# A change to a kernel

A Trainium2 kernel in raw Bass. Each change is traced through the code before it is run; then its result is given, and at the end why.

## The inputs

From the reference program:

~~~python
D_MODEL = 1024
BATCH = 1
SEQ = 512
DEPTH = 1
CHUNK = 64
N_MEM = 256
EPS = 1e-6
A_HEADS = 4
A_QK_DIM = 64
A_V_DIM = 2 * A_QK_DIM
A_WIDTH = A_HEADS * A_V_DIM
Q_BLOCK = 128
REL_BUCKETS = 32
REL_MAX_DIST = 128
B_HEADS = 4
B_K_DIM = 128
B_V_DIM = 128
B_WIDTH = B_HEADS * B_V_DIM
CONV_WIDTH = 4
X_HEADS = 4
X_HEAD_DIM = D_MODEL // X_HEADS
N_EXPERTS = 32
TOP_K = 4
D_FF = 1024
SWIGLU_LIMIT = 7.0
SWIGLU_ALPHA = 1.702
MOE_BLOCK = 128
IN_SPLIT_SIZES = (
    A_HEADS * 2 * A_QK_DIM,
    A_HEADS * 2 * A_QK_DIM,
    A_WIDTH,
    B_HEADS * B_K_DIM,
    B_HEADS * B_K_DIM,
    B_WIDTH,
    B_WIDTH,
    B_HEADS,
    B_HEADS,
    D_MODEL,
    D_MODEL,
)
IN_COLS = 512 + 512 + 512 + 512 + 512 + 512 + 512 + 4 + 4 + 1024 + 1024
kernel_name = "hybrid_diffattn_gdn_moe_block"
~~~

The reference program's inputs, by name, type and shape:

~~~text
x: float32 [1, 512, 1024]
mem: float32 [1, 256, 1024]
g_mix: float32 [1, 1024]
w_in: float32 [1, 1024, 5640]
rel_bias: float32 [32, 4]
lambda_q1: float32 [1, 64]
lambda_k1: float32 [1, 64]
lambda_q2: float32 [1, 64]
lambda_k2: float32 [1, 64]
g_subln: float32 [1, 128]
conv_w: float32 [1, 4, 1536]
a_log: float32 [1, 4]
dt_bias: float32 [1, 4]
g_out_b: float32 [1, 128]
w_up_a: float32 [1, 512, 1024]
w_up_b: float32 [1, 512, 1024]
w_out: float32 [1, 1024, 1024]
g_xattn: float32 [1, 1024]
g_mem: float32 [1, 1024]
w_q_x: float32 [1, 1024, 1024]
w_kv_x: float32 [1, 1024, 2048]
w_o_x: float32 [1, 1024, 1024]
g_moe: float32 [1, 1024]
w_router: float32 [1, 1024, 32]
b_router: float32 [1, 32]
w_mlp1: float32 [1, 32, 1024, 2048]
b_mlp1: float32 [1, 32, 2048]
w_mlp2: float32 [1, 32, 1024, 1024]
b_mlp2: float32 [1, 32, 1024]
g_final: float32 [1024]
~~~

## The kernel

This version passes the check below. Parts that the changes do not touch are left out, as marked.

~~~python
import math
from contextlib import ExitStack
import numpy as np
import concourse.bass as bass
from concourse import mybir
P = 128
F32 = mybir.dt.float32
BF16 = mybir.dt.bfloat16
I32 = mybir.dt.int32
U32 = mybir.dt.uint32
F32R = mybir.dt.float32r
ALU = mybir.AluOpType
ACT = mybir.ActivationFunctionType
AX = mybir.AxisListType
KB = 1024
D = 1024
S = 512
C = S // P
K = D // P
H = 4
MEM = 256
CHUNK = 64
NCH = S // CHUNK
E = 32
TOPK = 4
# ... lines 26 to 29 left out
LAMBDA_INIT = 0.8 - 0.6 * math.exp(0.0)
# ... lines 31 to 34 left out
MAXBLK = E + S * TOPK // P
# ... lines 36 to 42 left out
        half, g, k = u // 4, u % 4 // 2, u % 2 * 4
# ... lines 44 to 50 left out
V_MIX, V_X, V_MEM, V_MOE, V_CONV, V_SUB, V_OUT = 0, 8, 16, 24, 32, 80, 81
# ... lines 52 to 70 left out
        self.order, self.at, self.count = [], {}, {"act": 0, "dve": 0}
    def add(self, name, i, by):
        self.at[name, i] = (len(self.order), by, self.count[by])
        self.order.append((name, i, by, self.count[by]))
        self.count[by] += 1
LEVELS = ((2, C_M2), (4, C_M4), (8, C_M8), (16, C_M16), (32, C_M32))
UNITS = [(qt, h) for qt in range(C) for h in range(H)]
# ... lines 78 to 90 left out
def plan_tiles():
# ... lines 92 to 135 left out
    for kind, i in STEPS:
# ... lines 137 to 143 left out
        else:
            if i > 0:
                t.add("ws", i, "dve")
            t.add("ob", i, "act")
            if i < NCH - 1:
                t.add("st", i, "dve")
    for c in range(C):
        t.add("z", c, "act")
# ... lines 152 to 158 stand in the diff
        t.add("kx", j, "act")
    for i in range(4):
        t.add("vx", i, "act")
    for half in range(2):
        for n, by in (("ga", "act"), ("upa", "dve"), ("gb", "act"), ("upb", "dve")):
            for j in range(4):
                t.add(n, (half, j), by)
    for half in range(2):
# ... lines 167 to 173 stand in the diff
        if h < H:
            for c in range(C):
                t.add("xs", (h, c), "act")
        if h >= 1:
            for m in range(2):
# ... lines 179 to 186 stand in the diff
    t.add("log", 0, "dve")
    t.add("rank", 0, "dve")
    t.add("obl", 0, "dve")
    t.add("tab", 0, "dve")
# ... lines 191 to 193 left out
def weight_blocks():
# ... lines 195 to 197 left out
    for half in range(2):
        b += [("in", GA + 512 * half, ("ga", (half, 3))), ("upa", 512 * half, ("upa", (half, 3))),
              ("in", GB + 512 * half, ("gb", (half, 3))), ("upb", 512 * half, ("upb", (half, 3)))]
    for half in range(2):
        b.append(("out", 512 * half, ("wo", (half, 3))))
    for half in range(2):
        b.append(("qx", 512 * half, ("qx", 4 * half + 3)))
    for half in range(2):
        b.append(("ox", 512 * half, ("wx", (half, C - 1))))
    return b
# ... lines 208 to 213 stand in the diff
    xn_dram = scratch("normed_tokens", [S, D])
    y_dram = scratch("expert_rows", [S * TOPK, D])
    base = 16512
    MOEBUF, XOFF, RING = 7968, 32544, 48992
    def at(name, off, shape, dt=F32):
        return nc.alloc_sbuf_tensor_at(name, [P] + shape, dt, offset=base + off)
# ... lines 220 to 247 left out
    lowb = MOEBUF
# ... lines 249 to 257 left out
    vcol = at("vcol", o + 512, [82])
# ... lines 259 to 274 left out
    R = RING
    hT = at("hT", R, [K, S])
# ... lines 277 to 279 left out
    G0 = R + 40 * KB
    Kk = at("Kk", G0, [C, H, P])
    KBG = at("KBG", G0 + 8 * KB, [C, H, P])
    V = at("V", G0 + 16 * KB, [C, H, P])
    Q = at("Q", G0 + 24 * KB, [C, H, P])
    KT = at("KT", G0 + 32 * KB, [H, S])
    QT = at("QT", G0 + 40 * KB, [H, S])
    QDT = at("QDT", G0 + 48 * KB, [H, S])
    DEC = at("DEC", G0 + 56 * KB, [C, H, P])
# ... lines 289 to 294 stand in the diff
    bias_w = at("bias_w", R + 113 * KB + 64, [H])
    rel_oh = at("rel_oh", R + 114 * KB, [RELW])
    bias_l = at("bias_l", G0 + 32 * KB, [H, RELW])
    al_bc = at("al_bc", R + 119 * KB + 768, [2 * H])
    conv = at("conv", G0 + 56 * KB, [2, 512])
    convs = at("convs", G0 + 60 * KB, [2, 512])
    sqb = at("sqb", G0 + 64 * KB, [C * H, P])
    Dm = at("Dm", G0 + 32 * KB, [C, H, P])
    DmT = at("DmT", G0 + 40 * KB, [C, H, P])
    WT = at("WT", G0 + 8 * KB, [C, H, P])
    Ub = V
    OB = at("OB", G0 + 56 * KB, [C, H, P])
# ... lines 307 to 316 stand in the diff
    HN = at("HN", G0 + 16 * KB, [C, D])
    H2T = at("H2T", R, [K, S])
# ... lines 319 to 330 stand in the diff
    tsum = at("tsum", r0 + 320, [C])
    rk = at("rk", r0 + 384, [C * TOPK])
    osel = at("osel", r0 + 448, [C * TOPK])
    jb = at("jb", r0 + 512, [C * TOPK])
    slot = at("slot", r0 + 576, [C * TOPK])
    blk = at("blk", r0 + 640, [C * TOPK])
    rt1 = at("rt1", r0 + 704, [C * TOPK])
# ... lines 338 to 347 left out
    msums = at("msums", R + 146 * KB, [2 * C + 1, E])
    msum = msums[:, C:2 * C, :]
    hprod = at("hprod", R + 148 * KB, [C * TOPK, E])
    ranks = at("ranks", R + 150 * KB, [C, E])
    slot_hot = at("slot_hot", R + 128 * KB, [C * TOPK, P])
    blk_hot = at("blk_hot", R + 136 * KB, [C * TOPK, MAXBLK])
    oh_f = at("oh_f", R + 152 * KB, [MAXBLK])
# ... lines 355 to 362 stand in the diff
    n_ss, n_rst = tiny("n_ss", [16]), tiny("n_rst", [16])
    a_mx, a_sum, a_rs = tiny("a_mx", [2]), tiny("a_sum", [2]), tiny("a_rs", [2])
    x_mx, x_sum = tiny("x_mx", [8]), tiny("x_sum", [8])
    lam_e, lam = tiny("lam_e", [2]), tiny("lam", [1])
    with ExitStack() as ctx:
        sem = lambda n: ctx.enter_context(nc.semaphore(n))
        bank = [ctx.enter_context(nc.psum_tensor(f"bank{i}", [P, 512], F32)) for i in range(8)]
        filled = sem("psum_filled")
# ... lines 371 to 376 stand in the diff
        normed = sem("normed_rows_ready")
        silu_done = sem("silu_ready")
        g_pre, g_ready, g_cum, g_exp = sem("gate_logit_ready"), sem("softplus_ready"), sem("gate_sums_ready"), sem("gate_exp_ready")
        qn_done, qd_done, kv_done = sem("q_normed"), sem("q_decayed"), sem("k_v_scaled")
        dec_in, dec_exp, L_done = sem("decay_exponent"), sem("decay_ready"), sem("L_ready")
        q_used = sem("masked_L_ready")
        inv_done = sem("inverse_updated")
        s_in, s_exp, s_prob = sem("scores_ready"), sem("score_exp"), sem("probs_ready")
        x_again, mem_ld = sem("ld_x_again"), sem("ld_mem")
        x_max, x_exp, x_prob = sem("x_max_ready"), sem("x_exp_ready"), sem("x_probs_ready")
        xn_out = sem("normed_tokens_out")
        ld_route, ld_gm = sem("ld_router"), sem("ld_g_moe")
        r_step, w_exp = sem("routing_ready"), sem("expert_weight_exp")
        row_order = sem("row_moves_issued")
        pool_step, e_fin = sem("rows_cleared"), sem("expert_row_added")
        ld_b = sem("ld_expert_biases")
        b_ready = sem("bias_parts_ready")
        hot_ready = sem("slot_onehots_ready")
        tab_ready = sem("tables_ready")
        ld_u = [sem(f"ld_unit{u}") for u in range(UNITS_BLK)]
        hi_set, lo_set = sem("unit_high_part_set"), sem("unit_low_part_set")
        used = sem("units_used")
        idx_set, gath, turned = sem("row_numbers_set"), sem("rows_gathered"), sem("rows_turned")
        xgT_h, xgT_set = sem("token_columns_high"), sem("token_columns_set")
        glu_c, sig_c, act_c = sem("glu_ready"), sem("sigmoid_ready"), sem("act_ready")
        actT_p, actT_h, actT_c = sem("act_turned"), sem("act_columns_high"), sem("act_columns_set")
        hid_read, lin_c = sem("hidden_read_out"), sem("linear_ready")
        y_set, scat = sem("y_rows_set"), sem("rows_scattered")
        e_step = sem("expert_vector_step")
        ld_g, fin_sq_s, fin_var, fin_rs, fin_out, out_done = sem("ld_final_gain"), sem("final_squares"), sem("final_variance"), sem("final_rstd"), sem("final_rows"), sem("out_done")
        def wait_filled(eng, name, i):
            eng.wait_ge(filled, TILES.at[name, i][0] + 1)
# ... lines 409 to 414 stand in the diff
            if not (isinstance(value, int) and value <= 0):
                eng.wait_ge(s, value)
        def every_block(eng, body):
            nb = eng.value_load(n_blocks[0:1, 0:1], min_val=E, max_val=MAXBLK - 1)
            body(0)
            with eng.Fori(1, nb) as b:
                body(b)
            return nb
        def bc(ap, m):
            return ap.unsqueeze(2).to_broadcast([ap.shape[0], ap.shape[1], m])
        ld_fin = [sem(f"ld_rows{c}") for c in range(C)]
        block = ctx.enter_context(nc.Block())
        @block.sync
        def _(sp):
# ... lines 429 to 442 left out
            for n, (name, col, _) in enumerate(BLOCKS):
                if n >= NSLOT:
                    wait_filled(sp, *BLOCKS[n - NSLOT][2])
                w = src[name][:, col:col + 512].rearrange("(k p) n -> p k n", p=P)
                sp.dma_start(wslot[n % NSLOT][:, 0:w.shape[1], :], w).then_inc(ld_w[n % NSLOT], 16)
                if n == 2:
# ... lines 449 to 453 left out
                        sp.dma_start(bias_t[:, h, :], line).then_inc(bias_ld, 16)
                    wait_filled(sp, "hT", K - 1)
                    sp.dma_start(X[:, :, :], A["x"].rearrange("(c p) d -> p c d", p=P)).then_inc(x_again, 16)
# ... lines 457 to 463 stand in the diff
            sp.dma_start(aid_in[:, :], A["assign"]).then_inc(ld_route, 16)
            wait_filled(sp, "xo", (H - 1, 1))
            wait_filled(sp, "xp", (H - 1, 1))
            for part in range(3):
                rows = slice(part * E, (part + 1) * E)
                sp.dma_start(b_rows[rows, 0:2 * FF], A["b_mlp1"]).then_inc(ld_b, 16)
                sp.dma_start(b_rows[rows, 2 * FF:], A["b_mlp2"]).then_inc(ld_b, 16)
            sp.dma_start(g_moe_row[:, :], A["g_moe"].to_broadcast([P, D])).then_inc(ld_gm, 16)
            def load_unit(e, b, u):
                w, _, k, col = unit_place(u)
# ... lines 474 to 480 stand in the diff
                load_unit(0, 0, u)
            sp.wait_ge(normed, C + 3 + C + C)
            sp.dma_start(xn_dram.rearrange("(c p) d -> p c d", p=P), HN[:, :, :]).then_inc(xn_out, 16)
            wait_filled(sp, "log", 0)
            for u in (0, 1):
                load_unit(0, 0, u)
# ... lines 487 to 498 left out
            sp.dma_start(g_fin[:, :], A["g_final"].to_broadcast([P, D])).then_inc(ld_g, 16)
# ... lines 500 to 508 left out
        def _(pe):
            def begin(name, i):
                n = TILES.at[name, i][0]
                if n >= 8:
                    wait_read(pe, *TILES.order[n - 8][:2])
                return tile_of(name, i)
            def wslot_of(last):
                n = BLOCK_OF[last]
                pe.wait_ge(ld_w[n % NSLOT], 16 * (n // NSLOT + 1))
                return wslot[n % NSLOT]
            def transposes(name, i, pairs):
                t = begin(name, i)
                for n, src in enumerate(pairs):
                    ins = nc.tensor.transpose(t[0:src.shape[1], n * P:n * P + src.shape[0]], src, ident[0:src.shape[0], 0:src.shape[0]])
                ins.then_inc(filled, 1)
            def product(name, i, terms, cols=512, rows=P):
                t = begin(name, i)
                for n, (a, b) in enumerate(terms):
                    ins = nc.tensor.matmul(t[0:rows, 0:cols], a, b, start=(n == 0), stop=(n == len(terms) - 1))
                ins.then_inc(filled, 1)
            def per_head(name, i, terms):
                t = begin(name, i)
                for h in range(H):
                    ts = terms(h)
# ... lines 533 to 538 stand in the diff
            pe.wait_ge(lam_prod, 1)
            product("lam", 0, [(cst[0:64, 0:P], lam_in[0:64, 4:6])], cols=2)
            pe.wait_ge(ld_misc, 96)
            head_bias = lambda h: bias_w[0:REL, h:h + 1].to_broadcast([REL, P])
            for h in range(H):
                product("bv", h, [(head_bias(h), rel_oh[0:REL, 0:512])])
            per_head("bv", H, lambda h: [(head_bias(h), rel_oh[0:REL, 512:RELW])])
            for k in range(K):
                if k == 0:
                    pe.wait_ge(normed, C)
                transposes("hT", k, [X[:, c, k * P:(k + 1) * P] for c in range(C)])
            wait_read(pe, "hT", K - 1)
# ... lines 551 to 558 left out
            for c in range(C):
                for k in range(K):
                    ins = nc.tensor.matmul(t[:, c * 8:c * 8 + 8], hT[:, k, c * P:(c + 1) * P], w_ab[:, k, :], start=(k == 0), stop=(k == K - 1))
            ins.then_inc(filled, 1)
# ... lines 563 to 576 left out
            nc.tensor.matmul(t[:, 48:64], blk_col(CHUNK), gl, start=True, stop=True).then_inc(filled, 1)
# ... lines 578 to 615 left out
            def scan(n):
                c, lo = n // 2, CHUNK * (n % 2)
# ... lines 618 to 622 left out
                if n > 0:
                    wait_read(pe, "st", n - 1)
                    t = begin("ws", n)
                    for h in range(H):
                        ins = nc.tensor.matmul(t[r, h * P:(h + 1) * P], WT[:, c, h, r], state[:, n % 2, h, :], start=True, stop=True)
                    ins.then_inc(filled, 1)
                    wait_read(pe, "ws", n)
                t = begin("ob", n)
                for h in range(H):
                    if n > 0:
                        nc.tensor.matmul(t[r, h * P:(h + 1) * P], QDT[:, h, c * P + lo:c * P + lo + CHUNK], state[:, n % 2, h, :], start=True, stop=False)
                    ins = nc.tensor.matmul(t[r, h * P:(h + 1) * P], DECT[r, c, h, r], V[r, c, h, :], start=(n == 0), stop=True)
                ins.then_inc(filled, 1)
                if n < NCH - 1:
                    t = begin("st", n)
                    for h in range(H):
                        ins = nc.tensor.matmul(t[:, h * P:(h + 1) * P], Kk[r, c, h, :], V[r, c, h, :], start=True, stop=True)
                    ins.then_inc(filled, 1)
# ... lines 641 to 661 left out
            pe.wait_ge(normed, C + 1)
            for h in range(H):
                transposes("oaT", h, [OA[:, c, h, :] for c in range(C)])
            pe.wait_ge(normed, C + 2)
            for k in range(K):
                transposes("mT", k, [M[:, c, k * P:(k + 1) * P] for c in range(2)])
            pe.wait_ge(normed, C + 3)
# ... lines 669 to 702 stand in the diff
                    for c in range(C):
                        product("xs", (h, c), [(QX[:, 2 * h + m, c * P:(c + 1) * P], KX[:, 2 * h + m, :]) for m in range(2)], cols=MEM)
                if h >= 1:
                    g = h - 1
                    pe.wait_ge(x_prob, C * (g + 1))
                    for m in range(2):
                        transposes("xp", (g, m), [EP[:, g % 2, c, m * P:(m + 1) * P] for c in range(C)])
                    wait_read(pe, "xp", (g, 1))
                    for m in range(2):
# ... lines 712 to 722 stand in the diff
            wait_read(pe, "h3T", K - 1)
            pe.wait_ge(ld_route, 64)
            t = begin("log", 0)
            for c in range(C):
                for k in range(K):
                    ins = nc.tensor.matmul(t[:, c * E:(c + 1) * E], H2T[:, k, c * P:(c + 1) * P], w_r[:, k, :], start=(k == 0), stop=(k == K - 1))
            ins.then_inc(filled, 1)
# ... lines 730 to 732 left out
            for back in range(C + 1):
                ins = nc.tensor.matmul(t[:, 0:(C + 1) * E], cst[:, 0:P] if back else cst[:, P:2 * P],
                                       ms[:, (C - back) * E:(2 * C + 1 - back) * E], start=(back == 0), stop=(back == C))
            ins.then_inc(filled, 1)
# ... lines 737 to 739 left out
            nc.tensor.transpose(t[0:3 * E, P:2 * P], oend[:, :, :].rearrange("p a e -> p (a e)"), ident[:, :]).then_inc(filled, 1)
            t = begin("tab", 0)
            for i in range(C * TOPK):
                if i % TOPK == 0:
                    pe.wait_ge(hot_ready, i // TOPK + 2)
                ins = nc.tensor.matmul(t[:, 0:MAXBLK], slot_hot[:, i, :], blk_hot[:, i, :], start=(i == 0), stop=(i == C * TOPK - 1))
            ins.then_inc(filled, 1)
            pe.wait_ge(r_step, 3)
            product("eid", 0, [(ecol[0:E, :], oh_f[0:E, :])], cols=MAXBLK, rows=1)
            pe.wait_ge(freed["act"], TILES.count["act"])
            pe.wait_ge(freed["dve"], TILES.count["dve"])
            pe.wait_ge(b_ready, 1)
            pe.wait_ge(tab_ready, 4)
            def turn_rows(half):
                for n in range(4):
                    k = half * 4 + n
                    ins = nc.tensor.transpose(bank[5][:, n * P:(n + 1) * P], xg[:, k * P:(k + 1) * P], ident[:, :])
                ins.then_inc(turned, 1)
            def turn_act(b, half):
                pe.wait_ge(act_c, b * 2 + half + 1)
                wait_for(pe, actT_c, b * 2 + half)
                for n in range(4):
                    ins = nc.tensor.transpose(bank[4][:, n * P:(n + 1) * P], e_act[:, n * P:(n + 1) * P], ident[:, :])
                ins.then_inc(actT_p, 1)
# ... lines 764 to 768 left out
            def use_unit(b, u, hi, lo, banks):
                pe.wait_ge(lo_set, b * UNITS_BLK + u + 1)
                _, g, first, _ = unit_place(u)
                t = banks[g]
                for kk in range(4):
                    k = first + kk
                    cols = slice(kk * 512, (kk + 1) * 512)
# ... lines 776 to 778 left out
                    ins = nc.tensor.matmul(t[:, :], hi[:, k, :], wl, start=False, stop=(k == K - 1))
                ins.then_inc(used, 1)
# ... lines 781 to 811 left out
        def _(act):
            n = {}
            def op(ins, s=a_step):
                n[s] = n.get(s, 0) + 1
                ins.then_inc(s, 1)
                act.wait_ge(s, n[s])
            def readout(name, i, dst, func=ACT.Copy, cols=512, rows=slice(0, P), **kw):
                wait_filled(act, name, i)
                op(nc.scalar.activation(dst, tile_of(name, i)[rows, 0:cols], func, **kw), freed["act"])
            def rstd(w):
                k = n.get(rstd_done, 0)
                act.wait_ge(var_done, k + 1)
                op(nc.scalar.activation(n_rst[:, 0:w], n_ss[:, 0:w], ACT.Sqrt), rstd_done)
# ... lines 825 to 830 stand in the diff
            rstd(C)
            wait_read(act, "vec", 0)
            for k in range(K):
                readout("hT", k, hT[:, k, :], scale=vcol[:, V_MIX + k:V_MIX + k + 1])
            for name, dst in (("qa", qaT), ("ka", kaT)):
                for h in range(H):
                    readout(name, h, dst[:, h, :])
            for j in range(13):
# ... lines 839 to 843 left out
                if j >= 1:
                    dst = (Q, Kk, V)[(j - 1) // 4]
# ... lines 846 to 886 left out
            def turn(i):
                qt = UNITS[i][0]
                readout("pT", i, pT[i % 2][:, 0:qt + 1, :].rearrange("p k d -> p (k d)"), cols=(qt + 1) * P)
            def value(i):
                qt, h = UNITS[i]
                readout("oa", i, OA[:, qt, h, :], cols=P)
            def scan(i):
                c, lo = i // 2, CHUNK * (i % 2)
                r = slice(lo, lo + CHUNK)
# ... lines 896 to 932 stand in the diff
                        if c == 0 and h >= 2:
                            wait_filled(act, "xp", (h - 2, 1))
                        act.wait_ge(x_max, h * C + c + 1)
                        wait_filled(act, "xs", (h, c))
                        op(nc.scalar.activation(EP[:, h % 2, c, :], tile_of("xs", (h, c))[:, 0:MEM], ACT.Exp, bias=x_mx[:, h % 2 * 4 + c:h % 2 * 4 + c + 1], scale=X_SCALE,
                                                accum_out=x_sum[:, h % 2 * 4 + c:h % 2 * 4 + c + 1]), freed["act"])
                if h >= 1:
                    g = h - 1
                    for m in range(2):
# ... lines 942 to 947 stand in the diff
            rstd(C)
            for k in range(K):
                readout("h3T", k, H2T[:, k, :])
# ... lines 951 to 954 left out
            act.wait_ge(b_ready, 1)
            def split_unit(b, u):
                act.wait_ge(ld_u[u], b * 16 + 16)
                wait_for(act, used, b * UNITS_BLK + u + 1 - HI_RING)
                nc.scalar.activation(w_hi[:, u % HI_RING, :], w_land[u][:, :], ACT.Copy).then_inc(hi_set, 1)
            def sigmoid(b, half):
                act.wait_ge(glu_c, b * 2 + half + 1)
                wait_for(act, act_c, b * 2 + half)
                nc.scalar.activation(e_sig[:, :], e_glu[:, :], ACT.Sigmoid, scale=ALPHA).then_inc(sig_c, 1)
            def act_high(b, half):
                act.wait_ge(actT_p, b * 2 + half + 1)
                nc.scalar.activation(actT_hi[:, half * 4:half * 4 + 4, :].rearrange("p k d -> p (k d)"), bank[4][:, :], ACT.Copy).then_inc(actT_h, 1)
            def token_high(count, half):
                act.wait_ge(turned, count)
                nc.scalar.activation(xgT_hi[:, half * 4:half * 4 + 4, :].rearrange("p k d -> p (k d)"), bank[5][:, :], ACT.Copy).then_inc(xgT_h, 1)
            def y_out(b):
                act.wait_ge(used, (b + 1) * UNITS_BLK)
                for g in range(2):
                    nc.scalar.activation(yrow[:, g * 512:(g + 1) * 512], bank[6 + g][:, :], ACT.Copy).then_inc(y_set, 1)
# ... lines 974 to 1003 left out
        def _(dve):
            n = {}
            def op(ins, s=v_step):
                n[s] = n.get(s, 0) + 1
                ins.then_inc(s, 1)
                dve.wait_ge(s, n[s])
            def scaled(out_, in_, a, b=None, o1=ALU.mult, o2=None, s=v_step):
                op(nc.vector.tensor_scalar(out_, in_, a, b, o1, o2) if o2 is not None else nc.vector.tensor_scalar(out_, in_, a, None, o1), s)
            def tt(out_, a, b, o_, s=v_step):
                op(nc.vector.tensor_tensor(out_, a, b, o_), s)
# ... lines 1014 to 1045 left out
            for j in range(12):
# ... lines 1047 to 1052 left out
                for back in (1, 2, 3):
                    ins = nc.vector.scalar_tensor_tensor(out=b[:, back:], in0=t[:, 0:S - back], scalar=tap(3 - back), in1=b[:, back:], op0=ALU.mult, op1=ALU.add)
# ... lines 1055 to 1061 left out
            flat = lambda T: T[:, :, :, :].rearrange("p c h d -> p (c h) d")
            fc = lambda T: T[:, :, :].rearrange("p c h -> p (c h)")
            for T, last, sc in ((Q, 3, B_SCALE), (Kk, 7, None)):
                wait_read(dve, "ct", last)
# ... lines 1066 to 1074 left out
            for c in range(C):
                wait_filled(dve, "R", c)
                r = tile_of("R", c)[:, :].rearrange("p (h d) -> p h d", h=H)
# ... lines 1078 to 1097 left out
            for c in range(C):
                t = tile_of("G", c)
                for h in range(H):
                    ins = nc.vector.scalar_tensor_tensor(out=DEC[:, c, h, :], in0=t[:, h * P:(h + 1) * P], scalar=beta[:, c, h:h + 1], in1=DEC[:, c, h, :], op0=ALU.mult, op1=ALU.mult)
# ... lines 1102 to 1147 left out
            def scan(i):
                c, lo = i // 2, CHUNK * (i % 2)
# ... lines 1150 to 1154 left out
                if i < NCH - 1:
# ... lines 1156 to 1158 left out
                    if i == 0:
                        op(nc.vector.tensor_copy(nxt.rearrange("p h d -> p (h d)"), tile_of("st", i)[:, :]), freed["dve"])
                    else:
                        tt(state_d[:, :, :], state[:, i % 2], bc(el, P), ALU.mult)
                        tt(nxt.rearrange("p h d -> p (h d)"), state_d[:, :, :].rearrange("p h d -> p (h d)"), tile_of("st", i)[:, :], ALU.add, freed["dve"])
            for kind, i in STEPS:
                if kind == "score":
# ... lines 1166 to 1206 stand in the diff
                        wait_read(dve, "xs", (h - 2, C - 1))
                    for c in range(C):
                        s = h % 2 * 4 + c
                        wait_filled(dve, "xs", (h, c))
                        op(nc.vector.tensor_reduce(x_mx[:, s:s + 1], tile_of("xs", (h, c))[:, 0:MEM], AX.X, ALU.max))
# ... lines 1212 to 1214 left out
                        wait_read(dve, "xs", (h, c))
                        op(nc.vector.reciprocal(x_sum[:, s:s + 1], x_sum[:, s:s + 1]))
                        scaled(EP[:, h % 2, c, :], EP[:, h % 2, c, :], x_sum[:, s:s + 1], s=x_prob)
# ... lines 1218 to 1224 stand in the diff
            op(nc.vector.tensor_copy(bias_parts[0:E, :], b_hi[0:E, :]))
            tt(b_rows[q, :], b_rows[q, :], b_hi[q, :], ALU.subtract)
            op(nc.vector.tensor_copy(b_mid[q, :], b_rows[q, :]))
# ... lines 1228 to 1236 stand in the diff
            for c in range(C):
                op(nc.vector.scalar_tensor_tensor(out=HN[:, c, :], in0=X[:, c, :], scalar=n_rst[:, c:c + 1], in1=g_moe_row[:, :], op0=ALU.mult, op1=ALU.mult), normed)
            op(nc.vector.memset(msums[:, 0:C, :], 0.0))
# ... lines 1240 to 1288 left out
            for c in range(C):
                part = slice(c * TOPK, (c + 1) * TOPK)
# ... lines 1291 to 1315 left out
            def low_part(b, u):
                dve.wait_ge(hi_set, b * UNITS_BLK + u + 1)
                nc.vector.tensor_tensor(w_lo[u][:, :], w_land[u][:, :], w_hi[:, u % HI_RING, :].bitcast(F32), ALU.subtract).then_inc(lo_set, 1)
# ... lines 1319 to 1331 left out
            def low_columns(lo, hi, t, half, ready, count, done):
                dve.wait_ge(ready, count)
                cols = lambda a: a[:, half * 4:half * 4 + 4, :].rearrange("p k d -> p (k d)")
                nc.vector.tensor_tensor(cols(lo), t[:, :], cols(hi).bitcast(F32), ALU.subtract).then_inc(done, 1)
# ... lines 1336 to 1362 left out
            def variance(c):
                dve.wait_ge(fin_sq_s, c + 1)
                nc.vector.tensor_scalar(fin_ss[:, c:c + 1], fin_ss[:, c:c + 1], 1.0 / D, EPS, ALU.mult, ALU.add).then_inc(e_step, 1)
# ... lines 1366 to 1380 left out
        def _(pool):
            pool.wait_ge(tab_ready, 4)
            pool.wait_ge(b_ready, 1)
# ... lines 1384 to 1433 left out
~~~

## The check

Each version is built for the chip and then run in the instruction-level simulator with its race detector on. The run must end, and the outputs must be finite and agree with the reference within bounds. A version can fail by a data race, a semaphore race, a deadlock, NaN or inf, wrong values, a read of memory that it has not written, or a refusal by the build. The simulator fills memory that was never written with NaN and refuses most reads of bytes that still belong to an earlier tile. The race detector takes semaphore waits and drains, with what follows from them, as order. Queue order serves between TensorE's matmuls and transposes, except in the row-tile case below; on another engine it does not order a compute instruction's write after an earlier compute instruction's read, whatever the distance. It also counts as data races, when nothing orders them, two engines on one PSUM bank and 32-partition quadrant, reads included; two matmuls from different row tiles of one tiling mode into one bank and quadrant; and two Pool instructions in which different Q7 cores both read or both write the same 16 partitions, the cores being counted from each operand's start partition. A wait on an engine's compute instruction covers its earlier compute instructions. Most reads of SBUF or PSUM bytes last written under another tensor's name are refused, padding included.

## Change 1, to the kernel above

~~~diff
--- before.py
+++ after.py
@@ -152,7 +152,7 @@
     for h in range(H):
         t.add("oaT", h, "act")
     for k in range(K):
-        t.add("mT", k, "act")
+        t.add("mT", k, "dve")
     for h in range(H):
         t.add("obT", h, "act")
     for j in range(K):
@@ -167,7 +167,7 @@
         for c in range(C):
             t.add("wo", (half, c), "dve")
     for k in range(K):
-        t.add("h2T", k, "act")
+        t.add("h2T", k, "dve")
     for j in range(K):
         t.add("qx", j, "act")
     for h in range(H + 1):
@@ -179,8 +179,8 @@
                 t.add("xp", (h - 1, m), "act")
             for m in range(2):
                 t.add("xo", (h - 1, m), "dve")
-    for c in range(C):
-        for half in range(2):
+    for half in range(2):
+        for c in range(C):
             t.add("wx", (half, c), "dve")
     for k in range(K):
         t.add("h3T", k, "act")
@@ -208,6 +208,7 @@
 BLOCKS = weight_blocks()
 BLOCK_OF = {last: n for n, (_, _, last) in enumerate(BLOCKS)}
 NSLOT = 2
+SPLIT = [n for n, (_, _, last) in enumerate(BLOCKS) if last[0] in ("kx", "vx", "ga", "gb", "wo", "qx", "wx")]
 def build(nc, A, out):
     scratch = lambda name, shape: nc.dram_tensor(name, shape, F32, kind="Internal").ap()
     bias_dram = scratch("bias_lines", [H, P, RELW])
@@ -289,6 +290,18 @@
     DECT = at("DECT", G0 + 64 * KB, [C, H, P])
     OA = at("OA", R + 112 * KB, [C, H, P])
     OAT = at("OAT", R + 120 * KB, [H, S])
+    tw_hi = [at("tw_hi0", lowb + 8 * KB, [4, 512], F32R), at("tw_hi1", R + 112 * KB, [4, 512], F32R)]
+    wslot_lo = [at(f"wslot_lo{i}", R + (128 + 16 * i) * KB, [K, 512], F32R) for i in range(NSLOT)]
+    hT_hi = [at("hT_hi0", R + 32 * KB, [4, S], F32R), at("hT_hi1", lowb, [4, S], F32R)]
+    hT_lo = at("hT_lo", R, [K, S], F32R)
+    mT_hi = at("mT_hi", G0 + 8 * KB, [K, MEM], F32R)
+    mT_lo = at("mT_lo", G0, [K, MEM], F32R)
+    MT_hi = at("MT_hi", G0, [K, S], F32R)
+    MT_lo = at("MT_lo", R + 16 * KB, [K, S], F32R)
+    H2_hi = at("H2_hi", R, [K, S], F32R)
+    H2_lo = at("H2_lo", G0, [K, S], F32R)
+    OX_hi = at("OX_hi", G0, [K, S], F32R)
+    OX_lo = at("OX_lo", R, [K, S], F32R)
     wslot = [at(f"wslot{i}", R + (128 + 16 * i) * KB, [K, 512]) for i in range(NSLOT)]
     w_ab = at("w_ab", R + 112 * KB, [K, 2 * H])
     lam_in = at("lam_in", R + 113 * KB, [8])
@@ -307,10 +320,9 @@
     Z = at("Z", G0 + 32 * KB, [C, H, P])
     OBT = at("OBT", G0 + 40 * KB, [H, S])
     M = at("M", G0, [2, D])
-    mT = at("mT", G0 + 8 * KB, [K, MEM])
     KX = at("KX", G0 + 48 * KB, [K, MEM])
     VX = at("VX", G0 + 64 * KB, [2, D])
-    MT = at("MT", G0, [K, S])
+    msum_f = at("msum_f", G0 + 60 * KB, [4, 512])
     SG = at("SG", G0 + 16 * KB, [4, 512])
     SG2 = at("SG2", G0 + 24 * KB, [4, 512])
     mtmp = at("mtmp", G0 + 56 * KB, [512])
@@ -319,12 +331,11 @@
     QX = at("QX", R + 16 * KB, [K, S])
     PT = at("PT", R + 32 * KB, [2, 2, 512])
     EP = at("EP", G0 + 56 * KB, [2, C, MEM])
-    OXT = at("OXT", G0, [K, S])
     g_moe_row = at("g_moe_row", R + 108 * KB, [D])
-    w_r = at("w_r", R + 124 * KB, [K, E])
-    b_r = at("b_r", R + 125 * KB, [E])
-    logits = at("logits", R + 125 * KB + 128, [C, E])
-    r0 = R + 125 * KB + 640
+    w_r = at("w_r", lowb + 4 * KB, [K, E])
+    b_r = at("b_r", lowb + 5 * KB, [E])
+    logits = at("logits", lowb + 5 * KB + 128, [C, E])
+    r0 = lowb + 5 * KB + 640
     top8 = at("top8", r0, [C, 8])
     top8i = at("top8i", r0 + 128, [C, 8], U32)
     topf = at("topf", r0 + 256, [C, TOPK])
@@ -355,8 +366,8 @@
     tabf = at("tabf", R + 152 * KB + 256, [MAXBLK])
     tabz = at("tabz", R + 152 * KB + 512, [MAXBLK])
     b_rows = at("b_rows", G0 + 56 * KB, [2 * FF + D])
-    b_hi = at("b_hi", R + 112 * KB, [3 * D], BF16)
-    b_mid = at("b_mid", R + 118 * KB, [3 * D], BF16)
+    b_hi = at("b_hi", R + 72 * KB, [3 * D], BF16)
+    b_mid = at("b_mid", R + 78 * KB, [3 * D], BF16)
     yk = at("yk", RING, [C, TOPK, D])
     g_fin = at("g_fin", RING + 64 * KB, [D])
     fin_sq = at("fin_sq", RING + 68 * KB, [D])
@@ -371,6 +382,9 @@
         freed = {"act": sem("read_out_by_scalar"), "dve": sem("read_out_by_vector")}
         ld_const, ld_x, ld_vec, ld_misc = sem("ld_const"), sem("ld_x"), sem("ld_vec"), sem("ld_misc")
         ld_w = [sem(f"ld_weights{i}") for i in range(NSLOT)]
+        tw_hi_set, tw_lo_set, tw_used = sem("trunk_high_part_set"), sem("trunk_low_part_set"), sem("trunk_half_block_used")
+        h_high, h_low, mT_high, h2_high = sem("h_high_part_set"), sem("h_low_part_set"), sem("mem_high_part_set"), sem("h2_high_part_set")
+        merged_low = sem("merged_parts_set")
         v_step, a_step = sem("vector_step"), sem("scalar_step")
         lam_prod, bline_out, bias_ld = sem("lam_prod"), sem("bias_line_out"), sem("bias_loaded")
         sq_done, var_done, rstd_done = sem("squares_summed"), sem("variance_ready"), sem("rstd_ready")
@@ -409,6 +423,20 @@
         def wait_read(eng, name, i):
             _, by, nth = TILES.at[name, i]
             eng.wait_ge(freed[by], nth + 1)
+        def after(last):
+            return BLOCK_OF[last] + 1
+        def wait_tw_slot(eng, n, part):
+            i = SPLIT.index(n)
+            if i > 0:
+                if part == 0:
+                    eng.wait_ge(tw_used, i)
+                else:
+                    wait_filled(eng, *BLOCKS[SPLIT[i - 1]][2])
+            elif part == 0:
+                wait_filled(eng, "ob", NCH - 1)
+                wait_filled(eng, "oa", len(UNITS) - 1)
+            else:
+                wait_filled(eng, "oaT", H - 1)
         def tile_of(name, i):
             return bank[TILES.at[name, i][0] % 8]
         def wait_for(eng, s, value):
@@ -457,7 +485,7 @@
                 if n == 6:
                     wait_filled(sp, "ob", NCH - 1)
                     sp.dma_start(M[:, :, :], A["mem"].rearrange("(c p) d -> p c d", p=P)).then_inc(mem_ld, 16)
-            wait_filled(sp, "upa", (1, 3))
+            wait_filled(sp, "gb", (1, 3))
             sp.dma_start(w_r[:, :, :], A["w_router"].rearrange("(k p) n -> p k n", p=P)).then_inc(ld_route, 16)
             sp.dma_start(b_r[:, :], A["b_router"].to_broadcast([P, E])).then_inc(ld_route, 16)
             sp.dma_start(ecol[0:E, :], A["ecol"]).then_inc(ld_route, 16)
@@ -474,7 +502,10 @@
                 rows = (A["w_mlp1"], A["w_mlp2"])[w][bass.ds(e, 1)].rearrange("a (k p) n -> p (a k) n", p=P)
                 wait_for(sp, used, b * UNITS_BLK + u + 1 - UNITS_BLK)
                 sp.dma_start(w_land[u][:, :].rearrange("p (k n) -> p k n", k=4), rows[:, k:k + 4, col:col + 512]).then_inc(ld_u[u], 16)
-            for u in (2, 3, 4, 9, 10, 11):
+            for u in (2, 3, 4, 11):
+                load_unit(0, 0, u)
+            sp.wait_ge(b_ready, 1)
+            for u in (9, 10):
                 load_unit(0, 0, u)
             wait_filled(sp, "wx", (1, C - 1))
             for u in (5, 6):
@@ -533,6 +564,25 @@
                     for n, (a, b) in enumerate(ts):
                         ins = nc.tensor.matmul(t[:, h * P:(h + 1) * P], a, b, start=(n == 0), stop=(n == len(ts) - 1))
                 ins.then_inc(filled, 1)
+            def split_product(name, tiles, terms, cols=512):
+                n = BLOCK_OF[name, tiles[-1]]
+                at_ = SPLIT.index(n)
+                ts = [begin(name, i) for i in tiles]
+                for part in range(2):
+                    pe.wait_ge(tw_lo_set, 2 * at_ + part + 1)
+                    for j, i in enumerate(tiles):
+                        for kk in range(4):
+                            k = part * 4 + kk
+                            (a_hi, a_lo), (b_hi_, b_lo_) = terms(i, k, tw_hi[part][:, kk, :], wslot_lo[n % NSLOT][:, k, :])
+                            nc.tensor.matmul(ts[j][:, 0:cols], a_hi, b_hi_, start=(k == 0), stop=False)
+                            nc.tensor.matmul(ts[j][:, 0:cols], a_lo, b_hi_, start=False, stop=False)
+                            ins = nc.tensor.matmul(ts[j][:, 0:cols], a_hi, b_lo_, start=False, stop=(k == K - 1))
+                        if part == 1:
+                            ins.then_inc(filled, 1)
+                        elif j == len(tiles) - 1:
+                            ins.then_inc(tw_used, 1)
+            def h_parts(k, cols=slice(0, S)):
+                return hT_hi[k // 4][:, k % 4, cols], hT_lo[:, k, cols]
             pe.wait_ge(ld_const, 48)
             pe.wait_ge(ld_vec, 16)
             transposes("vec", 0, [vrow[0:82, :]])
@@ -669,34 +719,35 @@
             for h in range(H):
                 transposes("obT", h, [OB[:, c, h, :] for c in range(C)])
             wait_read(pe, "mT", K - 1)
-            for j in range(K):
-                w = wslot_of(("kx", j // 4 * 4 + 3))
-                product("kx", j, [(w[:, k, j % 4 * P:(j % 4 + 1) * P], mT[:, k, :]) for k in range(K)], cols=MEM)
-            for i in range(4):
-                w = wslot_of(("vx", i // 2 * 2 + 1))
-                product("vx", i, [(mT[:, k, i % 2 * P:(i % 2 + 1) * P], w[:, k, :]) for k in range(K)])
+            chunk = lambda a, j: a[:, j % 4 * P:(j % 4 + 1) * P]
+            for g in range(2):
+                split_product("kx", range(4 * g, 4 * g + 4), lambda j, k, hi, lo: ((chunk(hi, j), chunk(lo, j)), (mT_hi[:, k, :], mT_lo[:, k, :])), cols=MEM)
+            for g in range(2):
+                split_product("vx", (2 * g, 2 * g + 1), lambda i, k, hi, lo:
+                              ((mT_hi[:, k, i % 2 * P:(i % 2 + 1) * P], mT_lo[:, k, i % 2 * P:(i % 2 + 1) * P]), (hi, lo)))
+            pe.wait_ge(h_low, 2)
             wait_read(pe, "oaT", H - 1)
             wait_read(pe, "obT", H - 1)
             for half in range(2):
                 for gate, up, src in (("ga", "upa", OAT), ("gb", "upb", OBT)):
-                    w = wslot_of((gate, (half, 3)))
-                    for j in range(4):
-                        product(gate, (half, j), [(w[:, k, j * P:(j + 1) * P], hT[:, k, :]) for k in range(K)])
+                    split_product(gate, [(half, j) for j in range(4)], lambda i, k, hi, lo: ((chunk(hi, i[1]), chunk(lo, i[1])), h_parts(k)))
                     w = wslot_of((up, (half, 3)))
                     for j in range(4):
                         product(up, (half, j), [(w[:, k, j * P:(j + 1) * P], src[:, k, :]) for k in range(H)])
             wait_read(pe, "upb", (1, 3))
+            pe.wait_ge(merged_low, K)
+            def rows_product(name, half, a_hi, a_lo):
+                row_cols = lambda c: slice(c * P, (c + 1) * P)
+                split_product(name, [(half, c) for c in range(C)], lambda i, k, hi, lo:
+                              ((a_hi[:, k, row_cols(i[1])], a_lo[:, k, row_cols(i[1])]), (hi, lo)))
             for half in range(2):
-                w = wslot_of(("wo", (half, 3)))
-                for c in range(C):
-                    product("wo", (half, c), [(MT[:, k, c * P:(c + 1) * P], w[:, k, :]) for k in range(K)])
+                rows_product("wo", half, MT_hi, MT_lo)
             pe.wait_ge(normed, C + 3 + C)
             for k in range(K):
                 transposes("h2T", k, [HN[:, c, k * P:(k + 1) * P] for c in range(C)])
             wait_read(pe, "h2T", K - 1)
-            for j in range(K):
-                w = wslot_of(("qx", j // 4 * 4 + 3))
-                product("qx", j, [(w[:, k, j % 4 * P:(j % 4 + 1) * P], H2T[:, k, :]) for k in range(K)])
+            for g in range(2):
+                split_product("qx", range(4 * g, 4 * g + 4), lambda j, k, hi, lo: ((chunk(hi, j), chunk(lo, j)), (H2_hi[:, k, :], H2_lo[:, k, :])))
             wait_read(pe, "qx", K - 1)
             for h in range(H + 1):
                 if h < H:
@@ -712,11 +763,8 @@
                         j = 2 * g + m
                         product("xo", (g, m), [(VX[:, n, j * P:(j + 1) * P], PT[:, g % 2, n, :]) for n in range(2)])
             wait_read(pe, "xo", (H - 1, 1))
-            w_halves = [wslot_of(("wx", (half, C - 1))) for half in range(2)]
-            for c in range(C):
-                for half in range(2):
-                    w = w_halves[half]
-                    product("wx", (half, c), [(OXT[:, k, c * P:(c + 1) * P], w[:, k, :]) for k in range(K)])
+            for half in range(2):
+                rows_product("wx", half, OX_hi, OX_lo)
             pe.wait_ge(normed, C + 3 + C + C)
             for k in range(K):
                 transposes("h3T", k, [HN[:, c, k * P:(k + 1) * P] for c in range(C)])
@@ -825,6 +873,16 @@
             def squares(src, first, end):
                 for c in range(first, end):
                     op(nc.scalar.activation(HN[:, c, :], src[:, c, :], ACT.Square, accum_out=n_ss[:, c:c + 1]), sq_done)
+            def tw_high(n, part):
+                if n in SPLIT:
+                    wait_tw_slot(act, n, part)
+                    act.wait_ge(ld_w[n % NSLOT], 16 * (n // NSLOT + 1))
+                    op(nc.scalar.activation(tw_hi[part][:, :, :], wslot[n % NSLOT][:, part * 4:part * 4 + 4, :], ACT.Copy), tw_hi_set)
+            def around(last, readouts):
+                tw_high(after(last), 0)
+                readouts()
+                tw_high(after(last), 1)
+            kx0 = BLOCK_OF["kx", 3]
             readout("lam", 0, lam_e[:, :], ACT.Exp, cols=2)
             act.wait_ge(ld_x, 16 * C)
             squares(X, 0, C)
@@ -896,37 +954,50 @@
                 readout("ob", i, OB[r, c].rearrange("p h d -> p (h d)"), rows=r)
             for kind, i in STEPS:
                 {"scan": scan, "score": score, "turn": turn, "value": value}[kind](i)
-            for c in range(C):
-                readout("z", c, Z[:, c].rearrange("p h d -> p (h d)"), ACT.Silu)
+            tw_high(kx0, 0)
             rstd(16)
-            for h in range(H):
-                readout("oaT", h, OAT[:, h, :], scale=vcol[:, V_SUB:V_SUB + 1])
+            rstd(16)
             act.wait_ge(mem_ld, 16)
             for c in range(2):
                 op(nc.scalar.activation(sqb[:, c * 8:c * 8 + 8, :].rearrange("p a b -> p (a b)"), M[:, c, :], ACT.Square, accum_out=n_ss[:, c:c + 1]), sq_done)
             rstd(2)
+            for c in range(C):
+                readout("z", c, Z[:, c].rearrange("p h d -> p (h d)"), ACT.Silu)
+            for half in range(2):
+                op(nc.scalar.activation(hT_hi[half][:, :, :], hT[:, half * 4:half * 4 + 4, :], ACT.Copy), h_high)
+            for h in range(H):
+                readout("oaT", h, OAT[:, h, :], scale=vcol[:, V_SUB:V_SUB + 1])
+            tw_high(kx0, 1)
             for k in range(K):
-                readout("mT", k, mT[:, k, :], cols=MEM, scale=vcol[:, V_MEM + k:V_MEM + k + 1])
-            rstd(16)
+                wait_filled(act, "mT", k)
+                op(nc.scalar.activation(mT_hi[:, k, :], tile_of("mT", k)[:, 0:MEM], ACT.Copy, scale=vcol[:, V_MEM + k:V_MEM + k + 1]), mT_high)
             for h in range(H):
                 readout("obT", h, OBT[:, h, :], scale=vcol[:, V_OUT:V_OUT + 1])
-            for j in range(K):
-                readout("kx", j, KX[:, j, :], cols=MEM)
-            for i in range(4):
-                readout("vx", i, VX[:, i % 2, i // 2 * 512:(i // 2 + 1) * 512])
+            for g in range(2):
+                last = ("kx", 4 * g + 3)
+                around(last, lambda: [readout("kx", j, KX[:, j, :], cols=MEM) for j in range(4 * g, 4 * g + 4)])
+            for g in range(2):
+                around(("vx", 2 * g + 1), lambda: [readout("vx", i, VX[:, i % 2, i // 2 * 512:(i // 2 + 1) * 512]) for i in (2 * g, 2 * g + 1)])
             for half in range(2):
                 for name, up, dst in (("ga", "upa", SG), ("gb", "upb", SG2)):
-                    for j in range(4):
-                        if half:
-                            wait_read(act, up, (0, j))
-                        readout(name, (half, j), dst[:, j, :], ACT.Sigmoid)
+                    def gates():
+                        for j in range(4):
+                            if half:
+                                wait_read(act, up, (0, j))
+                            readout(name, (half, j), dst[:, j, :], ACT.Sigmoid)
+                    around((name, (half, 3)), gates)
+                    around((up, (half, 3)), lambda: None)
+            around(("wo", (0, C - 1)), lambda: wait_read(act, "wo", (0, C - 1)))
+            tw_high(after(("wo", (1, C - 1))), 0)
             wait_read(act, "wo", (1, C - 1))
             squares(X, 0, C)
             rstd(C)
+            tw_high(after(("wo", (1, C - 1))), 1)
             for k in range(K):
-                readout("h2T", k, H2T[:, k, :], scale=vcol[:, V_X + k:V_X + k + 1])
-            for j in range(K):
-                readout("qx", j, QX[:, j, :])
+                wait_filled(act, "h2T", k)
+                op(nc.scalar.activation(H2_hi[:, k, :], tile_of("h2T", k)[:, :], ACT.Copy, scale=vcol[:, V_X + k:V_X + k + 1]), h2_high)
+            for g in range(2):
+                around(("qx", 4 * g + 3), lambda: [readout("qx", j, QX[:, j, :]) for j in range(4 * g, 4 * g + 4)])
             for h in range(H + 1):
                 if h < H:
                     for c in range(C):
@@ -942,6 +1013,7 @@
                         if g >= 2 and m == 0:
                             wait_filled(act, "xo", (g - 2, 1))
                         readout("xp", (g, m), PT[:, g % 2, m, :])
+            around(("wx", (0, C - 1)), lambda: wait_read(act, "wx", (0, C - 1)))
             for c in range(C):
                 wait_read(act, "wx", (1, c))
                 squares(X, c, c + 1)
@@ -1166,41 +1238,84 @@
                     score(i)
                 elif kind == "scan":
                     scan(i)
-            def head_norm(T, extra_scale, z=None):
+            def head_norm(T, extra_scale, s):
                 tt(sqb[:, :, :], flat(T), flat(T), ALU.mult)
                 op(nc.vector.tensor_reduce(n_ss[:, :], sqb[:, :, :], AX.X, ALU.add))
                 inv_var(16, P)
                 if extra_scale != 1.0:
                     scaled(n_rst[:, :], n_rst[:, :], extra_scale)
-                tt(flat(T), flat(T), bc(n_rst[:, :], P), ALU.mult, v_step if z is not None else normed)
-                if z is not None:
-                    tt(flat(T), flat(T), flat(z), ALU.mult, normed)
+                tt(flat(T), flat(T), bc(n_rst[:, :], P), ALU.mult, s)
+            def tw_low(n, part):
+                if n in SPLIT:
+                    dve.wait_ge(tw_hi_set, 2 * SPLIT.index(n) + part + 1)
+                    k = slice(part * 4, part * 4 + 4)
+                    tt(wslot_lo[n % NSLOT][:, k, :], wslot[n % NSLOT][:, k, :], tw_hi[part][:, :, :].bitcast(F32), ALU.subtract, tw_lo_set)
+            def around(last, readouts):
+                tw_low(after(last), 0)
+                readouts()
+                tw_low(after(last), 1)
+            def low_from(name, k, lo, hi, gain, high, cols=S):
+                wait_filled(dve, name, k)
+                dve.wait_ge(high, k + 1)
+                op(nc.vector.scalar_tensor_tensor(out=lo, in0=tile_of(name, k)[:, 0:cols], scalar=gain, in1=hi.bitcast(F32), op0=ALU.mult, op1=ALU.subtract), freed["dve"])
+            kx0 = BLOCK_OF["kx", 3]
             wait_read(dve, "oa", len(UNITS) - 1)
             wait_filled(dve, "ob", NCH - 1)
-            head_norm(OA, 1.0 - LAMBDA_INIT)
+            head_norm(OA, 1.0 - LAMBDA_INIT, normed)
+            wait_read(dve, "ob", NCH - 1)
+            head_norm(OB, 1.0, v_step)
             row_norm(M, M, 2, C + 2)
-            wait_read(dve, "ob", NCH - 1)
+            tw_low(kx0, 0)
             wait_read(dve, "z", C - 1)
-            head_norm(OB, 1.0, Z)
+            tt(flat(OB), flat(OB), flat(Z), ALU.mult, normed)
+            tw_low(kx0, 1)
+            wait_filled(dve, "mT", K - 1)
+            for k in range(K):
+                low_from("mT", k, mT_lo[:, k, :], mT_hi[:, k, :], vcol[:, V_MEM + k:V_MEM + k + 1], mT_high, MEM)
+            for last in (("kx", 3), ("kx", 7)):
+                around(last, lambda: None)
+            dve.wait_ge(h_high, 2)
+            wait_filled(dve, "z", C - 1)
             for half in range(2):
+                k = slice(half * 4, half * 4 + 4)
+                tt(hT_lo[:, k, :], hT[:, k, :], hT_hi[half][:, :, :].bitcast(F32), ALU.subtract, h_low)
+            for last in (("vx", 1), ("vx", 3)):
+                around(last, lambda: None)
+            for half in range(2):
+                around(("ga", (half, 3)), lambda: None)
+                tw_low(after(("upa", (half, 3))), 0)
                 for j in range(4):
                     wait_filled(dve, "upa", (half, j))
                     wait_read(dve, "ga", (half, j))
-                    tt(MT[:, half * 4 + j, :], SG[:, j, :], tile_of("upa", (half, j))[:, :], ALU.mult, freed["dve"])
+                    tt(msum_f[:, j, :], SG[:, j, :], tile_of("upa", (half, j))[:, :], ALU.mult, freed["dve"])
+                tw_low(after(("upa", (half, 3))), 1)
+                around(("gb", (half, 3)), lambda: None)
+                tw_low(after(("upb", (half, 3))), 0)
                 for j in range(4):
+                    k = half * 4 + j
                     wait_filled(dve, "upb", (half, j))
                     wait_read(dve, "gb", (half, j))
-                    tt(mtmp[:, :], SG2[:, j, :], tile_of("upb", (half, j))[:, :], ALU.mult)
-                    tt(MT[:, half * 4 + j, :], MT[:, half * 4 + j, :], mtmp[:, :], ALU.add, freed["dve"])
+                    tt(mtmp[:, :], SG2[:, j, :], tile_of("upb", (half, j))[:, :], ALU.mult, freed["dve"])
+                    tt(msum_f[:, j, :], msum_f[:, j, :], mtmp[:, :], ALU.add)
+                    op(nc.vector.tensor_copy(MT_hi[:, k, :], msum_f[:, j, :]))
+                    tt(MT_lo[:, k, :], msum_f[:, j, :], MT_hi[:, k, :].bitcast(F32), ALU.subtract, merged_low)
+                tw_low(after(("upb", (half, 3))), 1)
             dve.wait_ge(x_again, 16)
             def residual(name, half, c):
                 wait_filled(dve, name, (half, c))
                 xs = X[:, c, half * 512:(half + 1) * 512]
                 tt(xs, xs, tile_of(name, (half, c))[:, :], ALU.add, freed["dve"])
-            for half in range(2):
-                for c in range(C):
-                    residual("wo", half, c)
+            around(("wo", (0, C - 1)), lambda: [residual("wo", 0, c) for c in range(C)])
+            tw_low(after(("wo", (1, C - 1))), 0)
+            for c in range(C):
+                residual("wo", 1, c)
             row_norm(HN, X, C, C + 2 + C)
+            tw_low(after(("wo", (1, C - 1))), 1)
+            wait_filled(dve, "wo", (1, C - 1))
+            for k in range(K):
+                low_from("h2T", k, H2_lo[:, k, :], H2_hi[:, k, :], vcol[:, V_X + k:V_X + k + 1], h2_high)
+            for last in (("qx", 3), ("qx", 7)):
+                around(last, lambda: None)
             for h in range(H + 1):
                 if h < H:
                     if h >= 2:
@@ -1218,7 +1333,9 @@
                 if h >= 1:
                     for m in range(2):
                         wait_filled(dve, "xo", (h - 1, m))
-                        op(nc.vector.tensor_copy(OXT[:, 2 * (h - 1) + m, :], tile_of("xo", (h - 1, m))[:, :]), freed["dve"])
+                        k, t = 2 * (h - 1) + m, tile_of("xo", (h - 1, m))
+                        op(nc.vector.tensor_copy(OX_hi[:, k, :], t[:, :]))
+                        tt(OX_lo[:, k, :], t[:, :], OX_hi[:, k, :].bitcast(F32), ALU.subtract, freed["dve"])
             dve.wait_ge(ld_b, 96)
             q = slice(0, 3 * E)
             op(nc.vector.tensor_copy(b_hi[q, :], b_rows[q, :]))
@@ -1228,9 +1345,9 @@
             op(nc.vector.tensor_copy(bias_parts[E:2 * E, :], b_mid[E:2 * E, :]))
             tt(b_rows[q, :], b_rows[q, :], b_mid[q, :], ALU.subtract)
             op(nc.vector.tensor_copy(bias_parts[2 * E:3 * E, :], b_rows[2 * E:3 * E, :]), b_ready)
-            for c in range(C):
-                for half in range(2):
-                    residual("wx", half, c)
+            around(("wx", (0, C - 1)), lambda: [residual("wx", 0, c) for c in range(C)])
+            for c in range(C):
+                residual("wx", 1, c)
             dve.wait_ge(sq_done, C + 2 + C + C)
             inv_var(C, D)
             dve.wait_ge(ld_gm, 16)
~~~

### Trace

1. The diff, in order.
- `plan_tiles`: `mT` and `h2T` become "dve" tiles; `wx` goes half-major.
- `SPLIT` lists the weight blocks cut into high and low float32r parts.
- New SBUF names: `tw_hi`, `wslot_lo` (over `wslot`), `hT_hi`, `hT_lo` (over `hT`), `mT_hi/lo`, `MT_hi/lo`, `H2_hi/lo`, `OX_hi/lo`, `msum_f`. `mT`, `MT`, `OXT` go. `w_r`, `b_r`, `logits` and the `r0` group, `b_hi` and `b_mid` move.
- New semaphores: `tw_hi_set`, `tw_lo_set`, `tw_used`, `h_high`, `h_low`, `mT_high`, `h2_high`, `merged_low`; helpers `after`, `wait_tw_slot`.
- SP: the router load waits on `gb`; units 9 and 10 wait on `b_ready`.
- PE: `split_product` for kx, vx, ga, gb, wo, qx, wx.
- ACT: `tw_high`, `around`, reordered norms and readouts.
- DVE: `tw_low`, `low_from`, merged rows through `msum_f`, split `OX`.

2. The half-block handshake at kx0. The printed blocks plus seven earlier ones (assumed: part of the list is left out) put kx at 7 and 8, vx at 9 and 10, ga at 11, upa at 12, gb at 13. For i = 0, part 0 waits for `ob` 7 and the last `oa`, part 1 for `oaT` 3. ACT sets `tw_hi_set` to 1, DVE writes `wslot_lo` and sets `tw_lo_set` to 1; PE needs `2*0+0+1` = 1. Part 1 gives 2 and 2. The counts meet.

3. Does the next block's part 0 deadlock? For block 8, ACT waits `tw_used` >= 1, which PE posts on the last tile of part 0 of kx0. PE there needs only `tw_lo_set` 1, `mT` read out and four banks. DVE reaches `mT` after `tw_low(kx0, 1)`, whose `tw_hi_set` 2 ACT sets before its `mT` loop. No cycle.

4. A middle trip, ga to gb. `after(("ga", ..))` is 12, not in `SPLIT`, so both `around`s skip it. `after(upa)` is 13, index 5: ACT waits `tw_used` 5, posted by ga as the fifth split product, then ga filled for part 1. DVE runs `tw_low(13, 0)`, the upa products, `tw_low(13, 1)`. ACT has read out ga by then, so `wait_read(dve, "ga", ..)` is met. The last trip, block 24 around wx half 0, has the same shape.

5. The reordered norms. ACT runs `rstd(16)` twice, squares of `M`, `rstd(2)`; DVE runs OA, OB, M. Could the squares overwrite `n_ss` or `sqb` while OB uses them? ACT's second `rstd` waits for OB's variance, posted after the reduction of `sqb`, and DVE takes `n_rst` only after that. The `normed` order is still OA, M, OB; the body of `row_norm` is left out.

6. In-place names. `hT_lo` covers `hT`: DVE waits `h_high` 2 and `z` 3 filled, after the last printed PE read of `hT`. `mT_lo` covers `M` (G0 to G0+8 KB) and is written after `wait_filled(dve, "mT", K - 1)`. `H2_lo` at G0 covers `MT_hi` and waits for `wo` (1, 3). `OX_lo` at R covers `H2_hi`; its write follows `xo`, which PE issues after qx. Each later reader uses the new name.

7. Low region. `hT_hi1` is at `lowb` to +8 KB, `tw_hi0` from +8 to +16 KB. `w_r` at +4 KB would hit `hT_hi1`, whose last reader is gb (1, 3); SP now waits for exactly that. The placements at lines 249-257 are left out.

8. Now `msum_f = at("msum_f", G0 + 60 * KB, [4, 512])`. Its size per partition is 4 × 512 × 4 = 8192 B, so G0+60 KB to G0+68 KB. Neighbours: `mtmp` is G0+56 to +58 KB, clear. `KX` is G0+48 KB plus 8 × 256 × 4 = 8 KB, ending at +56, clear. `VX = at("VX", G0 + 64 * KB, [2, D])` is 8 KB, G0+64 to +72 KB. The overlap is G0+64 to +68 KB: `msum_f[:, 2:4, :]` lies on all of `VX[:, 0, :]`.

9. Is `VX` live then? ACT writes it in `readout("vx", i, VX[:, i % 2, ..])`, with i = 0 and 2 filling row 0. Those precede the gate readouts on ACT, each confirmed by `op`. DVE's first `tt(msum_f[:, j, :], ..)` waits for `wait_read(dve, "ga", (half, j))`, and that `freed["act"]` count covers the vx readouts. So j = 2 and 3 overwrite `VX` row 0 in both halves, after it was filled.

10. Is `VX` written again? The only printed writer is the vx readout. Its reader is `product("xo", (g, m), [(VX[:, n, j * P:(j + 1) * P], ..) for n in range(2)])`; n = 0, j = 0 reads G0+64 KB to +64.5 KB. Those bytes were last written as `msum_f[:, 2, :]`. The former code merged straight into `MT` at G0 to +16 KB, away from `VX`.

11. Could this show as a race? vx readout to `msum_f` is ordered by `freed["act"]`; `msum_f` to xo by `merged_low` 8, which PE waits for before wo, ahead of xo. So it is an ordered read of another tensor's bytes.

12. Remaining places. `b_hi` and `b_mid` at R+72 to R+84 KB cover `Z` and part of `OBT`, both finished. `b_rows` covers G0+56 to +68 KB but loads after xo. `EP` reuses +56 to +64 KB after `msum_f` is done. The `wx` order matches in plan, PE and DVE. The split operands are SBUF; DVE takes one PSUM input in each mixed op.

13. Weighing: the handshakes close and no earlier race or hang appears in the printed lines. The overlap is certain on every schedule. The forecast is that the first `xo` product's read of `VX` row 0 will be refused because it holds `msum_f` data; without the refusal the values would be wrong.

Verdict before the run: it reads memory that it has not written, or goes out of bounds (chance of passing: 3 in 100).

### Result

The version read memory that it had not written, or went out of bounds.

~~~text
RuntimeError: Attempt to read data for sbuf tensor VX_166 (id: 123) accessed memory that's potentially conflicting with
  - msum_f_167 (line 220, 
~~~

## Trying a fix

Steps 8 to 10 found it. The refused tensor VX_166 is `VX`, and msum_f_167 is `msum_f`, whose columns 2 and 3 overwrite `VX[:, 0, :]` before `xo` reads it. The message is cut after line 220. `msum_f` needs 8 KB elsewhere; `Z` is already consumed.

~~~diff
--- before.py
+++ after.py
@@ -323,5 +323,5 @@
     KX = at("KX", G0 + 48 * KB, [K, MEM])
     VX = at("VX", G0 + 64 * KB, [2, D])
-    msum_f = at("msum_f", G0 + 60 * KB, [4, 512])
+    msum_f = at("msum_f", G0 + 32 * KB, [4, 512])
     SG = at("SG", G0 + 16 * KB, [4, 512])
     SG2 = at("SG2", G0 + 24 * KB, [4, 512])
~~~

`msum_f` now fills G0+32 to +40 KB, exactly `Z`, between `SG2` and `OBT`. The Vector engine last reads `Z` in the `OB` product, before it writes `msum_f`; `b_hi` reuses those bytes only after `xo`. `VX` stays intact and no count changes. The risks are an unprinted tensor placed there and a later fault, in the split `qx` or `wx` stage or the low-region placements, that the early stop hid. Chance of passing: 77 in 100.

The patched version passed the check.

The run confirms that `msum_f` can stand on the bytes of `Z`, and that no later stage hid a second fault from the simulator; the patched version was not run on a chip. The patch cures the overwrite: `VX` row 0 now survives from the vx readouts to xo. Only the offset changes, so no wait is added, no overlap given up and no part of the change undone.

## Why change 1 failed

The check's rule decides the case: most reads of bytes last written under another tensor's name are refused, this one included, even where every access is ordered. Before the change the products were merged straight into `MT`, away from `VX`, and no separate `msum_f` existed. The code settles the chip: row 0 of `VX` would be replaced by merged gate products, so xo would be wrong there too (not run).

The trace in hindsight. The forecast before the first run was right, and steps 8 to 10 decided it.

Step 2 assumed seven earlier blocks from left-out lines; step 5 rested on the unprinted `row_norm`, step 7 on unprinted placements near `lowb`.

The patched version keeps the handshakes, norm order and in-place names of steps 2 to 7, so its run clears them for the simulator.

To carry over. When a change adds a buffer at a hand-set SBUF offset, add up its end in bytes and compare its whole range with every tensor whose data is still to be read while the buffer is in use, not only with the one at its start. A tensor that is written anew before its next read may share the bytes once the buffer is done, as `b_hi` does here.
